# A change to a kernel

A Trainium2 kernel in Tile. Each change is traced through the code before it is run; then its result is given, and at the end why.

## The inputs

From the reference program:

~~~python
D_MODEL = 1024
BATCH = 1
SEQ = 1024
DEPTH = 1
EXPAND = 2
D_MIX = EXPAND * D_MODEL
RET_WIDTH = D_MIX // 2
MLA_WIDTH = D_MIX - RET_WIDTH
RET_V_DIM = 128
RET_QK_DIM = 64
RET_HEADS = RET_WIDTH // RET_V_DIM
MLA_V = 128
MLA_NOPE = 64
MLA_ROPE = 32
MLA_HEADS = MLA_WIDTH // MLA_V
Q_LORA = 384
KV_LORA = 256
CHUNK = 128
Q_BLOCK = 128
ROPE_BASE = 10000.0
EPS = 1e-6
SPLIT_SIZES = (
    RET_HEADS * RET_QK_DIM,
    RET_HEADS * RET_QK_DIM,
    RET_WIDTH,
    RET_WIDTH,
    Q_LORA,
    KV_LORA,
    MLA_ROPE,
    MLA_WIDTH,
)
D_IN = sum(SPLIT_SIZES)
kernel_name = "hybrid_retention_mla_block"
_drawn_inputs = setup_inputs
def setup_inputs(seed: int = 0) -> dict:
    key = jax.random.key(seed)
    ks = jax.random.split(key, 24)
    f32 = jnp.float32
    def nrm(k, shape, scale):
        return jax.random.normal(k, shape, f32) * scale
    def gain(k, shape):
        return 1.0 + 0.02 * jax.random.normal(k, shape, f32)
    x = jax.random.normal(ks[0], (BATCH, SEQ, D_MODEL), f32)
    c = jax.random.normal(ks[1], (BATCH, D_MODEL), f32)
    offsets = jax.random.randint(ks[2], (BATCH, 1), 0, 4096, dtype=jnp.int32)
    positions = jnp.arange(SEQ, dtype=jnp.int32)[None, :] + offsets
    heads = np.arange(RET_HEADS, dtype=np.float32)
    base_logit = jnp.asarray(np.log(2.0 ** (5.0 + heads) - 1.0), f32)
    return {
        "x": x,
        "c": c,
        "positions": positions,
        "norm_w": gain(ks[3], (D_MODEL,)),
        "w_ada": nrm(ks[4], (D_MODEL, 3 * D_MODEL), 0.2 * D_MODEL ** -0.5),
        "b_ada": nrm(ks[5], (3 * D_MODEL,), 0.02),
        "w_in": nrm(ks[6], (D_MODEL, D_IN), D_MODEL ** -0.5),
        "ret_decay_logit_fwd": base_logit + 0.1 * jax.random.normal(ks[7], (RET_HEADS,), f32),
        "ret_decay_logit_bwd": base_logit + 0.1 * jax.random.normal(ks[8], (RET_HEADS,), f32),
        "ret_gn_w": gain(ks[9], (RET_HEADS, RET_V_DIM)),
        "q_norm_w": gain(ks[10], (Q_LORA,)),
        "w_uq": nrm(ks[11], (Q_LORA, MLA_HEADS * (MLA_NOPE + MLA_ROPE)), Q_LORA ** -0.5),
        "kv_norm_w": gain(ks[12], (KV_LORA,)),
        "w_ukv": nrm(ks[13], (KV_LORA, MLA_HEADS * (MLA_NOPE + MLA_V)), KV_LORA ** -0.5),
        "qn_nope_w": gain(ks[14], (MLA_NOPE,)),
        "qn_rope_w": gain(ks[15], (MLA_ROPE,)),
        "kn_nope_w": gain(ks[16], (MLA_NOPE,)),
        "kn_rope_w": gain(ks[17], (MLA_ROPE,)),
        "mla_out_norm_w": gain(ks[18], (MLA_WIDTH,)),
        "w_out": nrm(ks[19], (D_MIX, D_MODEL), D_MIX ** -0.5),
    }
def setup_inputs(seed=0):
    import zlib
    import numpy as np
    out = dict(_drawn_inputs(seed))
    spreads = {}
    factors = {'norm_w': 8.0,
     'b_ada': 3.923,
     'ret_gn_w': 8.0,
     'q_norm_w': 8.0,
     'kv_norm_w': 8.0,
     'qn_nope_w': 8.0,
     'qn_rope_w': 8.0,
     'kn_nope_w': 8.0,
     'kn_rope_w': 8.0,
     'mla_out_norm_w': 8.0}
    for name, (base, spread) in spreads.items():
        noise = np.random.default_rng([zlib.crc32(name.encode()), seed]).standard_normal(out[name].shape)
        drawn = base * np.exp(spread * noise) if base else spread * noise
        out[name] = __import__('jax').numpy.asarray(drawn.astype(out[name].dtype))
    for name, factor in factors.items():
        out[name] = (out[name] * factor).astype(out[name].dtype)
    return out
~~~

## The kernel

This version passes the check below.

~~~python
from contextlib import ExitStack
import numpy as np
import concourse.bass as bass
import concourse.tile as tile
from concourse import mybir
from concourse.masks import make_identity
F32 = mybir.dt.float32
F32R = mybir.dt.float32r
I32 = mybir.dt.int32
AF = mybir.ActivationFunctionType
ALU = mybir.AluOpType
AX = mybir.AxisListType
PSUM = bass.MemoryType.PSUM
DRAM = bass.MemoryType.DRAM
P = 128
D = 1024
S = 1024
KT = D // P
NT = S // P
H = 8
QL = 384
KL = 256
EPS = 1e-6
MAGIC = 12582912.0
def body(tc, I, O):
    nc = tc.nc
    V, A, G, T, SY = nc.vector, nc.scalar, nc.gpsimd, nc.tensor, nc.sync
    top = ExitStack()
    const = top.enter_context(tc.tile_pool(name="const", bufs=1))
    dram = top.enter_context(tc.tile_pool(name="dram", bufs=1, space=DRAM))
    def ctile(name, cols, dt=F32):
        return const.tile([P, cols], dt, name=name, tag=name)
    sm_in = ctile("small", SMALL_N)
    SY.dma_start(out=sm_in, in_=I["small"])
    pos_i = ctile("pos", NT, I32)
    A.dma_start(out=pos_i, in_=I["pos"])
    (c_sb, nw, bada, lgt, gnw, qnw, kvnw, qk96, rw, monw, rowc, invf, rel) = (
        sm_in[:, o:o + n] for o, n in SMALL.values())
    rel = rel.rearrange("p (a b) -> p a b", a=3)
    ident = ctile("ident", P)
    make_identity(nc, ident)
    ones = ctile("ones", 1)
    V.memset(ones, 1.0)
    neghalf = ctile("neghalf", 24)
    V.memset(neghalf, -0.5)
    epst = ctile("epst", 24)
    V.memset(epst, EPS)
    def rstd(out, ms, n):
        e = const.tile([P, 24], F32, name="rs_e", tag="rs_e", bufs=3)
        G.tensor_tensor(out=e[:, :n], in0=ms, in1=epst[:, :n], op=ALU.add)
        G.tensor_tensor(out=out, in0=e[:, :n], in1=neghalf[:, :n], op=ALU.pow)
    def mm3(out, lh, ll, rh, rl, first, last, **kw):
        T.matmul(out, lh, rh, start=first, stop=False, **kw)
        T.matmul(out, lh, rl, start=False, stop=False, **kw)
        T.matmul(out, ll, rh, start=False, stop=last, **kw)
    p_lat = None
    s_h = ExitStack()
    s_ring = ExitStack()
    p_h = s_h.enter_context(tc.tile_pool(name="ph", bufs=1, side="left", reuse_waits="tile"))
    p_ring = s_ring.enter_context(tc.tile_pool(name="ring", bufs=7, side="right", reuse_waits="tile"))
    def split(raw, shape, tag_h="wh", tag_l="wl", pool=None):
        pool = pool or p_ring
        n = raw.shape[1]
        hi = pool.tile([P, n], F32R, name=tag_h, tag=tag_h)
        lo = pool.tile([P, n], F32R, name=tag_l, tag=tag_l)
        A.copy(out=hi, in_=raw)
        G.tensor_tensor(out=lo, in0=raw, in1=hi, op=ALU.subtract)
        return hi.rearrange(*shape[0], **shape[1]), lo.rearrange(*shape[0], **shape[1])
    def wpage(src, n, k, pool=None, tag="wr", bufs=2):
        raw = (pool or p_ring).tile([P, n], F32, name="wr", tag=tag, bufs=bufs)
        SY.dma_start(out=raw, in_=src)
        return split(raw, (("p (k n) -> p k n",), {"k": k}))
    ps1 = ExitStack()
    pp = ps1.enter_context(tc.tile_pool(name="ps1", bufs=1, space=PSUM, reuse_waits="tile"))
    def acc(n=512):
        return pp.tile([P, n], F32, name="acc", tag="acc", bufs=NACC)
    def sm(n=512):
        return pp.tile([P, n], F32, name="sm", tag="sm", bufs=8 - NACC)
    hh = [p_h.tile([P, S], F32R, name=f"hh{k}", tag=f"hh{k}") for k in range(KT)]
    hl = [p_h.tile([P, S], F32R, name=f"hl{k}", tag=f"hl{k}") for k in range(KT)]
    modg = ctile("modg", KT)
    s_w = [None] * KT
    ts_ = lambda t: slice(t * P, (t + 1) * P)
    rts = ExitStack()
    p_rc = rts.enter_context(tc.tile_pool(name="rc", bufs=1, side="left", reuse_waits="tile"))
    st = ExitStack()
    p_st = st.enter_context(tc.tile_pool(name="start", bufs=1, side="left", reuse_waits="tile"))
    sc_col = ctile("sc_col", KT)
    A.activation(sc_col, c_sb, AF.Silu)
    sc = p_ring.tile([P, D], F32, name="sc", tag="wr", bufs=2)
    def bcast_row(dst, r):
        for half in range(2):
            ps = sm()
            for q in range(4):
                t = half * 4 + q
                T.matmul(ps[:, ts_(q)], r[:, t:t + 1].broadcast_to([P, P]), ident, start=True, stop=True)
            A.copy(out=dst[:, half * 512:(half + 1) * 512], in_=ps)
    bcast_row(sc, sc_col)
    xn = p_st.tile([P, KT, S], F32, name="xn", tag="xn")
    r_x = ctile("r_x", NT)
    msq = ctile("msq", NT)
    def wa_tile(f, pool, tag, bufs):
        wa = pool.tile([P, D], F32, name="wa", tag=tag, bufs=bufs)
        SY.dma_start(out=wa, in_=I["w_ada"][f])
        return wa
    ld = {}
    def load(*what):
        for kind, n in what:
            if kind == "s" or kind == "b":
                ld[kind, n] = wa_tile(n + (KT if kind == "s" else 0), p_st, "xw", XW)
            else:
                t_ = p_st.tile([P, D], F32, name="x", tag="xw", bufs=XW)
                SY.dma_start(out=t_, in_=I["x"][ts_(n)] if kind == "x" else I["w_ret"][0][n])
                ld[kind, n] = t_
    def x_tile(t, bank):
        x_ = ld["x", t]
        A.activation(xn[:, :, ts_(t)], x_.rearrange("p (a b) -> p a b", b=P), AF.Square, accum_out=msq[:, t:t + 1])
        V.tensor_scalar(out=msq[:, t:t + 1], in0=msq[:, t:t + 1], scalar1=1.0 / D, scalar2=EPS, op0=ALU.mult, op1=ALU.add)
        G.tensor_tensor(out=r_x[:, t:t + 1], in0=msq[:, t:t + 1], in1=neghalf[:, 0:1], op=ALU.pow)
        V.tensor_scalar(out=x_, in0=x_, scalar1=r_x[:, t:t + 1], scalar2=None, op0=ALU.mult)
        for z in range(2):
            ps = bank()
            for q in range(4):
                T.transpose(ps[:, ts_(q)], x_[:, ts_(4 * z + q)], ident)
            dst, src = xn[:, 4 * z:4 * z + 4, ts_(t)], ps.rearrange("p (a b) -> p a b", a=4)
            if z == 0:
                A.copy(out=dst, in_=src)
            else:
                V.tensor_copy(out=dst, in_=src)
    b1s = {}
    def modulation(k):
        wa_s, wa_b = ld["s", k], ld["b", k]
        mp = p_st.tile([P, 2], F32, name="mp", tag="mp", bufs=3)
        V.scalar_tensor_tensor(out=wa_s, in0=wa_s, scalar=1.0, in1=sc, op0=ALU.mult, op1=ALU.mult,
                               accum_out=mp[:, 0:1])
        if k < KV0:
            V.scalar_tensor_tensor(out=wa_b, in0=wa_b, scalar=1.0, in1=sc, op0=ALU.mult, op1=ALU.mult,
                                   accum_out=mp[:, 1:2])
        else:
            G.tensor_tensor(out=wa_b, in0=wa_b, in1=sc, op=ALU.mult)
            A.activation(wa_b, wa_b, AF.Copy, accum_out=mp[:, 1:2])
        b1 = p_st.tile([P, 3], F32, name="b1", tag="b1", bufs=3)
        V.tensor_scalar(out=b1[:, 0:1], in0=mp[:, 0:1], scalar1=bada[:, KT + k:KT + k + 1], scalar2=1.0,
                        op0=ALU.add, op1=ALU.add)
        V.tensor_tensor(out=b1[:, 1:2], in0=b1[:, 0:1], in1=nw[:, k:k + 1], op=ALU.mult)
        V.tensor_tensor(out=b1[:, 2:3], in0=mp[:, 1:2], in1=bada[:, k:k + 1], op=ALU.add)
        b1s[k] = b1
    def features(k, half):
        sl = slice(half * 512, half * 512 + 512)
        V.tensor_scalar(out=xn[:, k, sl], in0=xn[:, k, sl], scalar1=b1s[k][:, 1:2], scalar2=b1s[k][:, 2:3],
                        op0=ALU.mult, op1=ALU.add)
        A.copy(out=hh[k][:, sl], in_=xn[:, k, sl])
        V.tensor_tensor(out=hl[k][:, sl], in0=xn[:, k, sl], in1=hh[k][:, sl], op=ALU.subtract)
    w0, acc0 = [], []
    def w_page(j):
        w0.append(split(ld["w", j], (("p (k n) -> p k n",), {"k": 2})))
    def products(k, lo, hi):
        wh, wl = w0[k // 2]
        for t in range(lo, hi):
            mm3(acc0[t], hh[k][:, ts_(t)], hl[k][:, ts_(t)], wh[:, k % 2], wl[:, k % 2], k == 0, k == KT - 1)
    load(*(("x", t) for t in range(4)), ("s", 0), ("b", 0), ("w", 0), ("x", 4))
    nxt = [("s", 1), ("b", 1), ("x", 5), ("x", 6)]
    for t in range(4):
        x_tile(t, acc)
        load(nxt[t])
    modulation(0)
    load(("x", 7), ("s", 2))
    w_page(0)
    load(("b", 2))
    acc0 += [acc() for _ in range(4)]
    features(0, 0)
    products(0, 0, 4)
    x_tile(4, sm)
    load(("w", 1))
    modulation(1)
    load(("s", 3), ("b", 3))
    features(1, 0)
    products(1, 0, 4)
    for t in range(5, NT):
        x_tile(t, sm)
        load((("s", 4), ("b", 4), ("w", 2))[t - 5])
    acc0 += [sm() for _ in range(NB0 - 4)]
    for k in range(2):
        features(k, 1)
        products(k, 4, NB0)
    for k in range(2, KT):
        modulation(k)
        if k < KT - 3:
            load(("s", k + 3), ("b", k + 3))
        if k % 2 == 0:
            w_page(k // 2)
            if k == 4:
                load(("w", 3))
        for half in range(2):
            features(k, half)
        products(k, 0, NB0)
    lg = ctile("lg", 16)
    lt = [ctile(f"lt{i}", 16) for i in range(5)]
    V.scalar_tensor_tensor(out=lt[0], in0=lgt, scalar=-1.0, in1=lgt, op0=ALU.mult, op1=ALU.max)
    A.activation(lt[1], lt[0], AF.Exp, scale=-1.0)
    V.tensor_scalar(out=lt[2], in0=lt[1], scalar1=2.0, scalar2=None, op0=ALU.add)
    V.reciprocal(out=lt[2], in_=lt[2])
    V.tensor_tensor(out=lt[1], in0=lt[1], in1=lt[2], op=ALU.mult)
    V.tensor_tensor(out=lt[2], in0=lt[1], in1=lt[1], op=ALU.mult)
    V.memset(lt[3], 1.0 / 17.0)
    for m in (15, 13, 11, 9, 7, 5, 3, 1):
        V.tensor_tensor(out=lt[3], in0=lt[3], in1=lt[2], op=ALU.mult)
        V.tensor_scalar(out=lt[3], in0=lt[3], scalar1=1.0 / m, scalar2=None, op0=ALU.add)
    V.tensor_tensor(out=lt[3], in0=lt[3], in1=lt[1], op=ALU.mult)
    V.tensor_scalar(out=lt[4], in0=lgt, scalar1=0.0, scalar2=None, op0=ALU.min)
    V.scalar_tensor_tensor(out=lg, in0=lt[3], scalar=-2.0, in1=lt[4], op0=ALU.mult, op1=ALU.add)
    lgs = ctile("lgs", H)
    V.tensor_copy(out=lgs[0:64], in_=lg[0:64, 0:8])
    V.tensor_copy(out=lgs[64:128], in_=lg[64:128, 8:16])
    gch = ctile("gch", H)
    A.activation(gch, lgs, AF.Exp, scale=128.0)
    kfac = const.tile([P, H, 2], F32, name="kfac", tag="kfac")
    A.activation(kfac[:, :, 0], lg[:, 0:8], AF.Exp, scale=rowc[:, 0:1])
    A.activation(kfac[:, :, 1], lg[:, 8:16], AF.Exp, scale=rowc[:, 1:2])
    V.tensor_scalar(out=kfac, in0=kfac, scalar1=0.125, scalar2=None, op0=ALU.mult)
    qfac = p_rc.tile([P, H, P], F32, name="qfac", tag="qfac")
    mask = p_rc.tile([P, H, P], F32, name="mask", tag="mask")
    for h in range(H):
        A.activation(qfac[:, h], rel[:, 2], AF.Exp, scale=lgs[:, h:h + 1])
        mt = p_st.tile([P, P], F32, name="mt", tag="mt", bufs=2)
        m2 = p_st.tile([P, P], F32, name="m2", tag="m2", bufs=1)
        G.tensor_scalar(out=mt, in0=rel[:, 1], scalar1=lg[:, 8 + h:9 + h], scalar2=0.0, op0=ALU.mult, op1=ALU.add)
        G.tensor_scalar(out=m2, in0=rel[:, 0], scalar1=lg[:, h:h + 1], scalar2=0.0, op0=ALU.mult, op1=ALU.add)
        G.tensor_tensor(out=mt, in0=mt, in1=m2, op=ALU.add)
        A.activation(mask[:, h], mt, AF.Exp)
    V.tensor_scalar(out=mask, in0=mask, scalar1=0.125, scalar2=None, op0=ALU.mult)
    Cr = const.tile([P, NT, 32], F32, name="Cr", tag="Cr")
    Sr = const.tile([P, NT, 32], F32, name="Sr", tag="Sr")
    posf = ctile("posf", NT)
    V.tensor_copy(out=posf, in_=pos_i)
    rtmp = p_st.tile([P, 4, NT, 32], F32, name="rtmp", tag="xw", bufs=XW)
    ang, nn, nh, yy = (rtmp[:, j] for j in range(4))
    for t in range(NT):
        V.tensor_scalar(out=ang[:, t], in0=invf, scalar1=posf[:, t:t + 1], scalar2=None, op0=ALU.mult)
    def rnd(out, in_, scale, magic):
        V.tensor_scalar(out=out, in0=in_, scalar1=scale, scalar2=magic, op0=ALU.mult, op1=ALU.add)
        V.tensor_scalar(out=out, in0=out, scalar1=-magic, scalar2=None, op0=ALU.add)
    def axpy(n, cst):
        V.scalar_tensor_tensor(out=yy, in0=n, scalar=-cst, in1=yy, op0=ALU.mult, op1=ALU.add)
    rnd(nn, ang, float(np.float32(1 / (2 * np.pi))), MAGIC)
    rnd(nh, nn, 1.0, MAGIC * 4096.0)
    V.tensor_tensor(out=nn, in0=nn, in1=nh, op=ALU.subtract)
    rest, parts = TWO_PI, []
    for bits in (9, 21, 33):
        cst = np.floor(rest * 2.0 ** bits) / 2.0 ** bits
        parts.append(float(cst))
        rest -= cst
    parts.append(float(np.float32(rest)))
    V.tensor_copy(out=yy, in_=ang)
    for cst in parts:
        axpy(nh, cst)
        axpy(nn, cst)
    rnd(nn, yy, float(np.float32(1 / (2 * np.pi))), MAGIC)
    two_hi = float(np.float32(TWO_PI))
    axpy(nn, two_hi)
    axpy(nn, TWO_PI - two_hi)
    V.tensor_scalar(out=yy, in0=yy, scalar1=PI_IN, scalar2=-PI_IN, op0=ALU.min, op1=ALU.max)
    A.activation(Sr, yy, AF.Sin)
    V.scalar_tensor_tensor(out=nn, in0=yy, scalar=-1.0, in1=yy, op0=ALU.mult, op1=ALU.max)
    V.tensor_scalar(out=nn, in0=nn, scalar1=-1.0, scalar2=HALF_PI, op0=ALU.mult, op1=ALU.add)
    A.activation(Cr, nn, AF.Sin)
    st.close()
    p_ret = rts.enter_context(tc.tile_pool(name="ret", bufs=1, side="left", reuse_waits="tile"))
    retD = dram.tile([H, P, S], F32, name="retD")
    mgD = dram.tile([H, P, S], F32, name="mgD")
    rbuf = [p_ret.tile([P, 8, 64], F32, name=f"rb{i}", tag=f"rb{i}") for i in range(2)]
    for b_ in rbuf:
        G.memset(b_, 0.0)
    for g in range(4):
        w = w0 if g == 0 else [wpage(I["w_ret"][g][j], 1024, 2) for j in range(4)]
        vv = []
        ST = p_ret.tile([P, NT, 2, P], F32, name="ST", tag="ST")
        sT = [None] * NT
        qdT = [None] * NT
        for t in range(NT):
            if g == 0 and t < NB0:
                ps = acc0[t]
            else:
                ps = acc()
                for k in range(KT):
                    wh, wl = w[k // 2]
                    mm3(ps, hh[k][:, ts_(t)], hl[k][:, ts_(t)], wh[:, k % 2], wl[:, k % 2], k == 0, k == KT - 1)
            v_ = p_ret.tile([P, 2, P], F32, name="v", tag="v", bufs=9)
            A.copy(out=v_.rearrange("p h d -> p (h d)"), in_=ps[:, 256:512])
            vv.append(v_)
            xq = ps[:, 0:256].rearrange("p (a d) -> p a d", d=32)
            t1 = p_ret.tile([P, 4, 2, 32], F32, name="t1", tag="t1", bufs=2)
            t2 = p_ret.tile([P, 4, 2, 32], F32, name="t2", tag="t2", bufs=2)
            V.tensor_tensor(out=t1.rearrange("p a b d -> p (a b) d"), in0=xq,
                            in1=Cr[:, t:t + 1].broadcast_to([P, 8, 32]), op=ALU.mult)
            V.tensor_tensor(out=t2.rearrange("p a b d -> p (a b) d"), in0=xq,
                            in1=Sr[:, t:t + 1].broadcast_to([P, 8, 32]), op=ALU.mult)
            r_ = rbuf[t % 2]
            rv = r_.rearrange("p (a z) d -> p a z d", z=2)[:, :, 0].rearrange("p a (b d) -> p a b d", b=2)
            G.tensor_tensor(out=rv[:, :, 0], in0=t1[:, :, 0], in1=t2[:, :, 1], op=ALU.subtract)
            G.tensor_tensor(out=rv[:, :, 1], in0=t1[:, :, 1], in1=t2[:, :, 0], op=ALU.add)
            V.tensor_copy(out=r_[:, 1:4:2], in_=r_[:, 0:4:2])
            kd = p_ret.tile([P, 2, 2, 64], F32, name="kd", tag="kd", bufs=2)
            for h in range(2):
                for d in range(2):
                    V.tensor_scalar(out=kd[:, h, d], in0=r_[:, 4 + 2 * h],
                                    scalar1=kfac[:, 2 * g + h, d:d + 1], scalar2=None, op0=ALU.mult)
            tp = sm(512)
            for a in range(4):
                T.transpose(tp[:, ts_(a)], r_[:, 2 * a:2 * a + 2].rearrange("p a b -> p (a b)"), ident)
            qkT_ = p_ret.tile([P, 4, P], F32, name="qkT", tag="qkT", bufs=2)
            A.copy(out=qkT_.rearrange("p a b -> p (a b)"), in_=tp)
            qdT_ = p_ret.tile([P, 2, P], F32, name="qdT", tag="qdT", bufs=8)
            V.tensor_tensor(out=qdT_, in0=tp[:, 0:256].rearrange("p (a b) -> p a b", a=2),
                            in1=qfac[:, 2 * g:2 * g + 2], op=ALU.mult)
            scp = sm(256)
            for h in range(2):
                T.matmul(scp[:, ts_(h)], qkT_[:, 2 + h], qkT_[:, h], start=True, stop=True)
            sT_ = p_ret.tile([P, 2, P], F32, name="sT", tag="sT", bufs=8)
            V.tensor_tensor(out=sT_, in0=scp.rearrange("p (h d) -> p h d", h=2), in1=mask[:, 2 * g:2 * g + 2],
                            op=ALU.mult)
            sT[t], qdT[t] = sT_, qdT_
            kv = sm(256)
            for h in range(2):
                T.matmul(kv[:, ts_(h)], kd[:, h].rearrange("p a b -> p (a b)"), v_[:, h], start=True, stop=True)
            kvv = kv.rearrange("p (h d) -> p h d", h=2)
            if t < NT - 1:
                if t == 0:
                    V.tensor_copy(out=ST[0:64, 1], in_=kvv[0:64])
                else:
                    for h in range(2):
                        V.scalar_tensor_tensor(out=ST[0:64, t + 1, h], in0=ST[0:64, t, h],
                                               scalar=gch[0:64, 2 * g + h:2 * g + h + 1], in1=kvv[0:64, h],
                                               op0=ALU.mult, op1=ALU.add)
            if t > 0:
                A.copy(out=ST[64:128, t - 1], in_=kvv[64:128])
        for t in range(NT - 2, 0, -1):
            for h in range(2):
                V.scalar_tensor_tensor(out=ST[64:128, t - 1, h], in0=ST[64:128, t, h],
                                       scalar=gch[64:128, 2 * g + h:2 * g + h + 1], in1=ST[64:128, t - 1, h],
                                       op0=ALU.mult, op1=ALU.add)
        wg = [wpage(I["w_rg"][g][j], 1024, 4) for j in range(2)]
        sg = p_ret.tile([P, 2, S], F32, name="sg", tag="sg")
        for h in range(2):
            for half in range(2):
                ps = acc()
                for k in range(KT):
                    wh, wl = wg[k // 4]
                    rh = hh[k][:, half * 512:half * 512 + 512]
                    rl = hl[k][:, half * 512:half * 512 + 512]
                    mm3(ps, wh[:, k % 4, ts_(h)], wl[:, k % 4, ts_(h)], rh, rl, k == 0, k == KT - 1)
                A.activation(sg[:, h, half * 512:half * 512 + 512], ps, AF.Silu)
        for half in range(2):
            mv = p_ret.tile([P, 4, 2, 2], F32, name="mv", tag="mv", bufs=2)
            ob = []
            for q in range(4):
                t = half * 4 + q
                op = sm(256)
                lo, hi = (64, 128) if t == 0 else (0, 64) if t == NT - 1 else (0, 128)
                for h in range(2):
                    T.matmul(op[:, ts_(h)], sT[t][:, h], vv[t][:, h], start=True, stop=False)
                    T.matmul(op[:, ts_(h)], qdT[t][lo:hi, h], ST[lo:hi, t, h], start=False, stop=True)
                o_ = p_ret.tile([P, 2, P], F32, name="o", tag="o", bufs=5)
                A.copy(out=o_.rearrange("p h d -> p (h d)"), in_=op)
                for h in range(2):
                    bs = p_ret.tile([P, 6], F32, name="bs", tag="bs", bufs=4)
                    V.bn_stats(out=bs, in_=o_[:, h])
                    V.bn_aggr(out=mv[:, q, h], in_=bs)
                ob.append(o_)
            rst = p_ret.tile([P, 4, 2], F32, name="rst", tag="rst", bufs=2)
            rstd(rst.rearrange("p a b -> p (a b)"), mv[:, :, :, 1].rearrange("p a b -> p (a b)"), 8)
            for q in range(4):
                for h in range(2):
                    V.tensor_scalar(out=ob[q][:, h], in0=ob[q][:, h], scalar1=mv[:, q, h, 0:1],
                                    scalar2=rst[:, q, h:h + 1], op0=ALU.subtract, op1=ALU.mult)
            for h in range(2):
                tp = sm()
                for q in range(4):
                    T.transpose(tp[:, ts_(q)], ob[q][:, h], ident)
                ro = p_ret.tile([P, 512], F32, name="ro", tag="ro", bufs=2)
                V.scalar_tensor_tensor(out=ro, in0=tp, scalar=gnw[:, 2 * g + h:2 * g + h + 1],
                                       in1=sg[:, h, half * 512:half * 512 + 512], op0=ALU.mult, op1=ALU.mult)
                SY.dma_start(out=retD[2 * g + h, :, half * 512:half * 512 + 512], in_=ro)
                if "dbg_ret" in O:
                    SY.dma_start(out=O["dbg_ret"][2 * g + h, :, half * 512:half * 512 + 512], in_=ro)
    def mla_gate(n, pool, tag):
        wg = [wpage(I["w_mg"][n][j], 1024, 4) for j in range(2)]
        for h in range(2):
            for half in range(2):
                ps = acc()
                sl = slice(half * 512, half * 512 + 512)
                for k in range(KT):
                    wh, wl = wg[k // 4]
                    mm3(ps, wh[:, k % 4, ts_(h)], wl[:, k % 4, ts_(h)], hh[k][:, sl], hl[k][:, sl],
                        k == 0, k == KT - 1)
                mo = pool.tile([P, 512], F32, name=tag, tag=tag, bufs=2)
                A.activation(mo, ps, AF.Silu)
                A.dma_start(out=mgD[2 * n + h, :, sl], in_=mo)
    for n in range(MG0):
        mla_gate(n, p_ret, "qkT")
    rts.close()
    s_ck, s_cq = ExitStack(), ExitStack()
    p_ck = s_ck.enter_context(tc.tile_pool(name="latk", bufs=1, side="right", reuse_waits="tile"))
    p_lat = s_cq.enter_context(tc.tile_pool(name="latq", bufs=1, side="right", reuse_waits="tile"))
    lw = ExitStack()
    p_lw = lw.enter_context(tc.tile_pool(name="latw", bufs=1, side="right", reuse_waits="tile"))
    cqh = [p_lat.tile([P, S], F32R, name=f"cqh{j}", tag=f"cqh{j}") for j in range(3)]
    cql = [p_lat.tile([P, S], F32R, name=f"cql{j}", tag=f"cql{j}") for j in range(3)]
    ckh = [p_ck.tile([P, S], F32R, name=f"ckh{j}", tag=f"ckh{j}") for j in range(2)]
    ckl = [p_ck.tile([P, S], F32R, name=f"ckl{j}", tag=f"ckl{j}") for j in range(2)]
    mtab = {}
    for i, (nm, tab) in enumerate((("Cq", Cr), ("Sq", Sr), ("Ck", Cr), ("Sk", Sr))):
        m = p_lat.tile([P, NT, 2, 16], F32, name=nm, tag=nm)
        w_ = rw[:, 32 * (i // 2):32 * (i // 2) + 32].rearrange("p (a d) -> p a d", a=2)
        V.tensor_tensor(out=m, in0=tab[:, :, 0:32:2].unsqueeze(2).broadcast_to([P, NT, 2, 16]),
                        in1=w_.unsqueeze(1).broadcast_to([P, NT, 2, 16]), op=ALU.mult)
        mtab[nm] = m
    krp = p_lat.tile([P, NT, 2, 16], F32, name="krp", tag="krp")
    def mla_rope(out, x, Ct, St, n, pool):
        t1 = pool.tile([P, n, 2, 16], F32, name=f"rp1_{n}", tag=f"rp1_{n}", bufs=2)
        t2 = pool.tile([P, n, 2, 16], F32, name=f"rp2_{n}", tag=f"rp2_{n}", bufs=2)
        V.tensor_tensor(out=t1, in0=x, in1=Ct.unsqueeze(1).broadcast_to([P, n, 2, 16]), op=ALU.mult)
        V.tensor_tensor(out=t2, in0=x, in1=St.unsqueeze(1).broadcast_to([P, n, 2, 16]), op=ALU.mult)
        G.tensor_tensor(out=out[:, :, 0], in0=t1[:, :, 0], in1=t2[:, :, 1], op=ALU.subtract)
        G.tensor_tensor(out=out[:, :, 1], in0=t1[:, :, 1], in1=t2[:, :, 0], op=ALU.add)
    def gate_column():
        sc2 = p_lw.tile([P, D], F32, name="sc2", tag="sc2")
        bcast_row(sc2, sc_col)
        for k in range(KT):
            wa = wa_tile(16 + k, p_lw, "wa", 1)
            V.scalar_tensor_tensor(out=wa, in0=wa, scalar=1.0, in1=sc2, op0=ALU.mult, op1=ALU.mult,
                                   accum_out=modg[:, k:k + 1])
        V.tensor_tensor(out=modg, in0=modg, in1=bada[:, 16:24], op=ALU.add)
    for unit in range(2):
        if unit == 1:
            gate_column()
        nm, parts_, his, los, wts = (("w_cq", ((0, 384),), cqh, cql, qnw),
                                     ("w_ckv", ((0, 256), (256, 288)), ckh, ckl, kvnw))[unit]
        n = parts_[-1][1]
        w = [wpage(I[nm][j], 2 * n, 2) for j in range(4)]
        for half in range(2):
            nrm = []
            for q in range(4):
                t = half * 4 + q
                ps = acc(n)
                for k in range(KT):
                    wh, wl = w[k // 2]
                    mm3(ps, hh[k][:, ts_(t)], hl[k][:, ts_(t)], wh[:, k % 2], wl[:, k % 2], k == 0, k == KT - 1)
                np_ = len(parts_)
                ss = p_lw.tile([P, 2], F32, name="ss", tag="ss", bufs=2)
                for i, (c0, c1) in enumerate(parts_):
                    jk = p_lw.tile([P, 384], F32, name="jk", tag="jk", bufs=1)
                    A.activation(jk[:, :c1 - c0], ps[:, c0:c1], AF.Square, accum_out=ss[:, i:i + 1])
                    V.tensor_scalar(out=ss[:, i:i + 1], in0=ss[:, i:i + 1], scalar1=1.0 / (c1 - c0), scalar2=EPS,
                                    op0=ALU.mult, op1=ALU.add)
                rr = p_lw.tile([P, 2], F32, name="rr", tag="rr", bufs=2)
                G.tensor_tensor(out=rr[:, :np_], in0=ss[:, :np_], in1=neghalf[:, :np_], op=ALU.pow)
                a_ = p_lw.tile([P, 384], F32, name="cn", tag="cn", bufs=6)
                for i, (c0, c1) in enumerate(parts_):
                    V.tensor_scalar(out=a_[:, c0:c1], in0=ps[:, c0:c1], scalar1=rr[:, i:i + 1], scalar2=None,
                                    op0=ALU.mult)
                if unit == 1:
                    mla_rope(krp[:, t:t + 1], a_[:, 256:288].rearrange("p (n a d) -> p n a d", n=1, a=2),
                             mtab["Ck"][:, t], mtab["Sk"][:, t], 1, p_lw)
                nrm.append(a_)
            for j in range(len(his)):
                tp = sm()
                for q in range(4):
                    T.transpose(tp[:, ts_(q)], nrm[q][:, ts_(j)], ident)
                sl = slice(half * 512, half * 512 + 512)
                A.activation(his[j][:, sl], tp, AF.Copy, scale=wts[:, j:j + 1])
                V.scalar_tensor_tensor(out=los[j][:, sl], in0=tp, scalar=wts[:, j:j + 1], in1=his[j][:, sl],
                                       op0=ALU.mult, op1=ALU.subtract)
    for n in range(MG0, 4):
        mla_gate(n, p_lat, "mo")
    lw.close()
    xyD = dram.tile([KT, P, S], F32, name="xyD")
    so = ExitStack()
    p_o = so.enter_context(tc.tile_pool(name="reto", bufs=1, side="right", reuse_waits="tile"))
    ohl = [[p_o.tile([P, S], F32R, name=f"o{n}{k}", tag=f"o{n}{k}") for n in "hl"] for k in range(2)]
    raws = [p_o.tile([P, S], F32, name="wro", tag="wro", bufs=2) for _ in range(2)]
    s_h.close()
    p_o2 = so.enter_context(tc.tile_pool(name="reto2", bufs=1, side="left", reuse_waits="tile"))
    ohl += [[p_o2.tile([P, S], F32R, name=f"o{n}{k}", tag=f"o{n}{k}") for n in "hl"] for k in range(2, KT)]
    oh, ol = zip(*ohl)
    for k in range(KT):
        raw = raws[k] if k < 2 else p_o.tile([P, S], F32, name="wro", tag="wro", bufs=2)
        SY.dma_start(out=raw, in_=retD[k])
        A.copy(out=oh[k], in_=raw)
        eng = V if k % 2 == 0 else G
        eng.tensor_tensor(out=ol[k], in0=raw, in1=oh[k], op=ALU.subtract)
    for f in range(KT):
        wh, wl = wpage(I["w_out"][f][0], 1024, KT)
        for z in range(2):
            sl = slice(z * 512, z * 512 + 512)
            ps = acc() if z == 0 else sm()
            for k in range(KT):
                mm3(ps, wh[:, k], wl[:, k], oh[k][:, sl], ol[k][:, sl], k == 0, k == KT - 1)
            xt = p_o2.tile([P, 512], F32, name="xt", tag="xt", bufs=4)
            SY.dma_start(out=xt, in_=I["xT"][f][:, sl])
            V.scalar_tensor_tensor(out=xt, in0=ps, scalar=modg[:, f:f + 1], in1=xt, op0=ALU.mult, op1=ALU.add)
            A.dma_start(out=xyD[f][:, sl], in_=xt)
    wuq = [wpage(I["w_uq"][j], 768, 1) for j in range(3)]
    wkv = [[None, None], [None, None]]
    for z in range(2):
        for j in range(2):
            wkv[j][z] = wpage(I["w_ukv"][j][z], 768, 1)
    so.close()
    s_v, s_qk, s_uw = ExitStack(), ExitStack(), ExitStack()
    p_v = s_v.enter_context(tc.tile_pool(name="pv", bufs=1, side="left", reuse_waits="tile"))
    p_qk = s_qk.enter_context(tc.tile_pool(name="pqk", bufs=1, side="left", reuse_waits="tile"))
    p_uw = s_uw.enter_context(tc.tile_pool(name="uw", bufs=1, side="left", reuse_waits="tile"))
    vall = p_v.tile([P, H, S], F32, name="vall", tag="vall")
    sqa = p_v.tile([P, S], F32, name="sqa", tag="sqa")
    q4 = [p_qk.tile([P, 4, H, 96], F32, name=f"q4{i}", tag=f"q4{i}") for i in range(2)]
    k4 = [p_qk.tile([P, 4, H, 96], F32, name=f"k4{i}", tag=f"k4{i}") for i in range(2)]
    qs = [q4[t // 4][:, t % 4] for t in range(NT)]
    ks = [k4[t // 4][:, t % 4] for t in range(NT)]
    for t in range(NT):
        ss = p_uw.tile([P, 24], F32, name="ss2", tag="ss2", bufs=2)
        for z in range(2):
            ps = acc(384)
            for j in range(3):
                wh, wl = wuq[j]
                c_ = slice(384 * z, 384 * z + 384)
                mm3(ps, cqh[j][:, ts_(t)], cql[j][:, ts_(t)], wh[:, 0, c_], wl[:, 0, c_], j == 0, j == 2)
            hs = slice(4 * z, 4 * z + 4)
            pv_ = ps.rearrange("p (h d) -> p h d", h=4)
            A.copy(out=qs[t][:, hs], in_=pv_)
            sq = p_ring.tile([P, 4, 96], F32, name="sq2", tag="wr", bufs=2)
            A.activation(sq, pv_, AF.Square, scale=0.125)
            V.tensor_reduce(out=ss[:, hs], in_=sq[:, :, 0:64], op=ALU.add, axis=AX.X)
            V.tensor_reduce(out=ss[:, 16 + 4 * z:20 + 4 * z], in_=sq[:, :, 64:96], op=ALU.add, axis=AX.X)
        ps = acc()
        for j in range(2):
            wh, wl = wkv[j][0]
            mm3(ps, ckh[j][:, ts_(t)], ckl[j][:, ts_(t)], wh[:, 0, 0:512], wl[:, 0, 0:512], j == 0, j == 1)
        pk = ps.rearrange("p (h d) -> p h d", h=8)
        A.copy(out=ks[t][:, :, 0:64], in_=pk)
        sq = p_ring.tile([P, H, 64], F32, name="sq3", tag="wr", bufs=2)
        A.activation(sq, pk, AF.Square, scale=0.125)
        V.tensor_reduce(out=ss[:, 8:16], in_=sq, op=ALU.add, axis=AX.X)
        V.tensor_scalar(out=ss[:, 0:16], in0=ss[:, 0:16], scalar1=EPS, scalar2=None, op0=ALU.add)
        V.tensor_scalar(out=ss[:, 16:24], in0=ss[:, 16:24], scalar1=2.0, scalar2=EPS, op0=ALU.mult, op1=ALU.add)
        rr = p_uw.tile([P, 24], F32, name="rr2", tag="rr2", bufs=2)
        G.tensor_tensor(out=rr, in0=ss, in1=neghalf, op=ALU.pow)
        if t == NT - 1:
            A.activation(ctile("warm", 1), rr[:, 0:1], AF.Exp, scale=0.0)
        for x_, r0, n in ((qs[t][:, :, 0:64], 0, 64), (qs[t][:, :, 64:96], 16, 32), (ks[t][:, :, 0:64], 8, 64)):
            V.tensor_tensor(out=x_, in0=x_, in1=rr[:, r0:r0 + 8].unsqueeze(2).broadcast_to([P, 8, n]), op=ALU.mult)
        qr = qs[t][:, :, 64:96].rearrange("p h (a d) -> p h a d", a=2)
        mla_rope(qr, qr, mtab["Cq"][:, t], mtab["Sq"][:, t], 8, p_uw)
        A.copy(out=ks[t][:, :, 64:96], in_=krp[:, t].rearrange("p a d -> p (a d)").unsqueeze(1).broadcast_to([P, 8, 32]))
    s_uw.close()
    s_cq.close()
    s_hd = ExitStack()
    p_hd = s_hd.enter_context(tc.tile_pool(name="hd", bufs=2, side="left", reuse_waits="tile"))
    sc_ = 96.0 ** -0.5
    def hd_pair(nm):
        return (p_hd.tile([P, S], F32R, name=nm + "h", tag=nm + "h"), p_hd.tile([P, S], F32R, name=nm + "l", tag=nm + "l"))
    def prep(h, bank):
        ops = {}
        def tr(nm, src, col, half):
            def go():
                if half == 0:
                    ops[nm] = hd_pair(nm)
                hi, lo = ops[nm]
                tp = bank()
                for q in range(4):
                    T.transpose(tp[0:96, ts_(q)], src[half * 4 + q][:, h], ident)
                sl = slice(half * 512, half * 512 + 512)
                A.activation(hi[0:96, sl], tp[0:96], AF.Copy, scale=qk96[0:96, col:col + 1])
                V.scalar_tensor_tensor(out=lo[0:96, sl], in0=tp[0:96], scalar=qk96[0:96, col:col + 1],
                                       in1=hi[0:96, sl], op0=ALU.mult, op1=ALU.subtract)
            return go
        def vsplit():
            vh = p_at.tile([P, S], F32R, name="vh", tag="vh", bufs=2)
            vl = p_at.tile([P, S], F32R, name="vl", tag="vl", bufs=2)
            A.copy(out=vh, in_=vall[:, h])
            G.tensor_tensor(out=vl, in0=vall[:, h], in1=vh, op=ALU.subtract)
            ops["v"] = (vh, vl)
        return ops, [tr("k", ks, 1, 0), tr("k", ks, 1, 1), tr("q", qs, 0, 0), tr("q", qs, 0, 1), vsplit]
    cur, todo = prep(0, sm)
    for p_ in todo[:4]:
        p_()
    for z, c0, n, h0 in ((0, 512, 256, 0), (1, 0, 512, 2), (1, 512, 256, 6)):
        for t in range(NT):
            ps = acc(n)
            for j in range(2):
                wh, wl = wkv[j][z]
                mm3(ps, ckh[j][:, ts_(t)], ckl[j][:, ts_(t)], wh[:, 0, c0:c0 + n], wl[:, 0, c0:c0 + n], j == 0, j == 1)
            A.copy(out=vall[:, h0:h0 + n // P, ts_(t)], in_=ps.rearrange("p (h d) -> p h d", d=P))
    s_ck.close()
    s_ring.close()
    ps1.close()
    at = ExitStack()
    p_at = at.enter_context(tc.tile_pool(name="att", bufs=1, side="right", reuse_waits="tile"))
    pps = at.enter_context(tc.tile_pool(name="ps2", bufs=2, space=PSUM, reuse_waits="tile"))
    todo[4]()
    def pt_bank():
        return pps.tile([P, 512], F32, name="pt", tag="pt", bufs=PT)
    def scores(ops, i):
        (qh, ql), (kh, kl) = ops["q"], ops["k"]
        sp = pps.tile([P, S], F32, name="sp", tag="sp")
        for half in range(2):
            sl = slice(half * 512, half * 512 + 512)
            mm3(sp[:, sl], qh[0:96, ts_(i)], ql[0:96, ts_(i)], kh[0:96, sl], kl[0:96, sl], True, True)
        st_ = p_at.tile([P, 4], F32, name="st", tag="st", bufs=4)
        V.tensor_reduce(out=st_[:, 0:1], in_=sp, op=ALU.max, axis=AX.X)
        V.tensor_scalar(out=st_[:, 1:2], in0=st_[:, 0:1], scalar1=-sc_, scalar2=None, op0=ALU.mult)
        pr = p_at.tile([P, S], F32, name="pr", tag="pr", bufs=2 + SKEW)
        A.activation(pr, sp, AF.Exp, bias=st_[:, 1:2], scale=sc_, accum_out=st_[:, 2:3])
        V.reciprocal(out=st_[:, 3:4], in_=st_[:, 2:3])
        G.tensor_scalar(out=pr, in0=pr, scalar1=st_[:, 3:4], scalar2=0.0, op0=ALU.mult, op1=ALU.add)
        return pr
    pbuf = {}
    def turn(pr, i):
        if i % 2 == 0:
            pbuf["h"] = [p_at.tile([P, 4, 256], F32R, name="ph", tag="ph", bufs=4) for _ in range(2)]
            pbuf["l"] = [p_at.tile([P, 4, 256], F32R, name="pl", tag="pl", bufs=4) for _ in range(2)]
        ph, pl = pbuf["h"], pbuf["l"]
        c_ = slice((i % 2) * P, (i % 2) * P + P)
        for half in range(2):
            tp = pt_bank()
            for q in range(4):
                T.transpose(tp[:, ts_(q)], pr[:, ts_(half * 4 + q)], ident)
            tv = tp.rearrange("p (a b) -> p a b", a=4)
            A.copy(out=ph[half][:, :, c_], in_=tv)
            V.tensor_tensor(out=pl[half][:, :, c_], in0=tv, in1=ph[half][:, :, c_], op=ALU.subtract)
    def values(ops, h, i):
        vh, vl = ops["v"]
        ph, pl = pbuf["h"], pbuf["l"]
        po = pps.tile([P, 256], F32, name="po", tag="po", bufs=PO)
        for j in range(NT):
            mm3(po, vh[:, ts_(j)], vl[:, ts_(j)], ph[j // 4][:, j % 4], pl[j // 4][:, j % 4], j == 0, j == NT - 1)
        sl = slice(256 * (i // 2), 256 * (i // 2) + 256)
        if h < H - 1:
            A.copy(out=vall[:, h, sl], in_=po)
            return
        sq = p_at.tile([P, 256], F32, name="sqh", tag="sqh", bufs=2)
        A.activation(sq, po, AF.Square)
        V.scalar_tensor_tensor(out=vall[:, h, sl], in0=po, scalar=monw[:, h:h + 1], in1=last["mg"][:, sl],
                               op0=ALU.mult, op1=ALU.mult)
        hi, lo = last["uh"]
        A.copy(out=hi[:, sl], in_=vall[:, h, sl])
        V.tensor_tensor(out=lo[:, sl], in0=vall[:, h, sl], in1=hi[:, sl], op=ALU.subtract)
        V.tensor_tensor(out=sqa[:, sl], in0=sqa[:, sl], in1=sq, op=ALU.add)
    def head_end(h):
        if h == 0:
            A.activation(sqa, vall[:, h], AF.Square)
        elif h < H - 1:
            sq = p_at.tile([P, S], F32, name="sqh", tag="sqh", bufs=2)
            G.tensor_tensor(out=sq, in0=vall[:, h], in1=vall[:, h], op=ALU.mult)
            G.tensor_tensor(out=sqa, in0=sqa, in1=sq, op=ALU.add)
        if h < H - 1:
            mg = p_at.tile([P, S], F32, name="mg", tag="mg", bufs=2)
            SY.dma_start(out=mg, in_=mgD[h])
            V.tensor_scalar(out=mg, in0=mg, scalar1=monw[:, h:h + 1], scalar2=None, op0=ALU.mult)
            G.tensor_tensor(out=vall[:, h], in0=vall[:, h], in1=mg, op=ALU.mult)
    uh, w3, last = {}, {}, {}
    def usplit(h, hi, lo, eng):
        def go():
            A.copy(out=hi, in_=vall[:, h])
            eng.tensor_tensor(out=lo, in0=vall[:, h], in1=hi, op=ALU.subtract)
            uh[h] = (hi, lo)
        return go
    def w3page(f):
        def go():
            raw = p_at.tile([P, D], F32, name="mg", tag="mg", bufs=2)
            SY.dma_start(out=raw, in_=I["w_out"][f][1])
            hi, lo = w3h[:, f % 3], w3l[:, f % 3]
            A.copy(out=hi, in_=raw)
            G.tensor_tensor(out=lo, in0=raw, in1=hi, op=ALU.subtract)
            w3[f] = (hi, lo)
        return go
    def last_begin():
        last["mg"] = p_at.tile([P, S], F32, name="mg", tag="mg", bufs=2)
        SY.dma_start(out=last["mg"], in_=mgD[H - 1])
    heads, queue = {0: cur}, []
    for n in range(H * NT + SKEW):
        h, i = divmod(n, NT)
        if n < H * NT:
            if i == 0 and h + 1 < H:
                heads[h + 1], todo = prep(h + 1, pt_bank)
            elif i == 0:
                u3h = p_qk.tile([P, 3, S], F32R, name="u3h", tag="q40")
                u3l = p_qk.tile([P, 3, S], F32R, name="u3l", tag="q41")
                w3h = p_qk.tile([P, 3, D], F32R, name="w3h", tag="k40")
                w3l = p_qk.tile([P, 3, D], F32R, name="w3l", tag="k41")
                todo = [w3page(0), usplit(0, *hd_pair("k"), G), usplit(1, *hd_pair("q"), V), w3page(1),
                        usplit(2, u3h[:, 0], u3l[:, 0], V), usplit(3, u3h[:, 1], u3l[:, 1], G)]
                last_begin()
                uh[H - 1] = last["uh"] = (u3h[:, 2], u3l[:, 2])
            pr = scores(heads[h], i)
        if n >= SKEW:
            lh, li, lp = queue.pop(0)
            turn(lp, li)
            if li % 2:
                values(heads[lh], lh, li)
            if li == NT - 1:
                head_end(lh)
        if n < H * NT:
            if 1 <= i <= len(todo):
                todo[i - 1]()
            queue.append((h, i, pr))
    usplit(4, p_at.tile([P, S], F32R, name="vh", tag="vh", bufs=2), p_at.tile([P, S], F32R, name="vl", tag="vl", bufs=2), V)()
    usplit(5, *hd_pair("k"), G)()
    usplit(6, *hd_pair("q"), V)()
    rb3 = sqa
    def branch_norm():
        ssq = pps.tile([P, 256], F32, name="po", tag="po", bufs=PO)
        for t in range(NT):
            T.matmul(ssq[:, t:t + 1], sqa[:, ts_(t)], ones, start=True, stop=True)
        ms3 = ctile("ms3", NT)
        V.tensor_scalar(out=ms3, in0=ssq[:, 0:NT], scalar1=1.0 / 1024, scalar2=EPS, op0=ALU.mult, op1=ALU.add)
        r3 = ctile("r3", NT)
        G.tensor_tensor(out=r3, in0=ms3, in1=neghalf[:, :NT], op=ALU.pow)
        for z in range(2):
            ps = pt_bank()
            for q in range(4):
                t = 4 * z + q
                T.matmul(ps[:, ts_(q)], r3[:, t:t + 1].broadcast_to([P, P]), ident, start=True, stop=True)
            A.copy(out=rb3[:, z * 512:z * 512 + 512], in_=ps)
    for f in range(KT):
        if f + 2 < KT:
            w3page(f + 2)()
        hi, lo = w3[f]
        if f == KT - 1:
            out = [pt_bank()[:, 0:256] for _ in range(3)] + [pps.tile([P, 256], F32, name="po", tag="po", bufs=PO)]
        elif f % 3 == 2:
            out = [pt_bank(), pt_bank()]
        else:
            ys = pps.tile([P, S], F32, name="sp", tag="sp")
            out = [ys[:, 0:512], ys[:, 512:1024]]
        n = S // len(out)
        cols = [slice(c, c + n) for c in range(0, S, n)]
        for y, sl in zip(out, cols):
            for k in range(H):
                uh_, ul_ = uh[k]
                mm3(y, hi[:, ts_(k)], lo[:, ts_(k)], uh_[:, sl], ul_[:, sl], k == 0, k == H - 1)
        if f == 0:
            branch_norm()
        for y, sl in zip(out, cols):
            xt = p_at.tile([P, n], F32, name="pl", tag="pl", bufs=4)
            SY.dma_start(out=xt, in_=xyD[f][:, sl])
            yt = p_at.tile([P, n], F32, name="pr", tag="pr", bufs=2 + SKEW)
            V.tensor_tensor(out=yt, in0=y, in1=rb3[:, sl], op=ALU.mult)
            V.scalar_tensor_tensor(out=xt, in0=yt, scalar=modg[:, f:f + 1], in1=xt, op0=ALU.mult, op1=ALU.add)
            SY.dma_start(out=O["out"][ts_(f), sl], in_=xt)
    at.close()
    s_hd.close()
    s_qk.close()
    s_v.close()
    top.close()
SMALL, SMALL_N = {}, 0
for _n, _w in (("c", KT), ("norm_w", KT), ("b_ada", 24), ("logits", 16), ("gn_w", H), ("q_norm_w", 3), ("kv_norm_w", 2),
               ("qk96", 2), ("rope_w", 64), ("mla_out_norm_w", H), ("rowc", 8), ("invf", 32), ("rel", 3 * P)):
    SMALL[_n] = (SMALL_N, _w)
    SMALL_N += _w
PT, PO, SKEW = 3, 1, 2
NB0, NACC, XW, KV0 = 6, 4, 8, 2
MG0 = 2
TWO_PI = 2 * np.pi
PI_IN = 3.1415925
HALF_PI = float(np.float32(np.pi / 2))
def layout(x, c, positions, norm_w, w_ada, b_ada, w_in, ret_decay_logit_fwd, ret_decay_logit_bwd, ret_gn_w,
           q_norm_w, w_uq, kv_norm_w, w_ukv, qn_nope_w, qn_rope_w, kn_nope_w, kn_rope_w, mla_out_norm_w, w_out):
    col = lambda a: np.ascontiguousarray(a.reshape(-1, P).T)
    i = np.arange(P, dtype=np.float32)
    a = {}
    a["x"] = x[0]
    a["xT"] = x[0].T.reshape(KT, P, S)
    a["c"] = col(c[0])
    a["pos"] = col(positions[0])
    a["norm_w"] = col(norm_w)
    a["b_ada"] = col(b_ada)
    a["w_ada"] = w_ada.T.reshape(24, P, D)
    a["logits"] = np.broadcast_to(np.concatenate([ret_decay_logit_fwd, ret_decay_logit_bwd]), (P, 16))
    a["gn_w"] = ret_gn_w.T
    a["q_norm_w"] = col(q_norm_w)
    a["kv_norm_w"] = col(kv_norm_w)
    one = np.ones(32, np.float32)
    a["qk96"] = np.stack([np.concatenate([qn_nope_w, one, one]), np.concatenate([kn_nope_w, one, one])], 1)
    a["rope_w"] = np.broadcast_to(np.concatenate([qn_rope_w, kn_rope_w]), (P, 64))
    a["mla_out_norm_w"] = col(mla_out_norm_w)
    rowc = np.zeros((P, 8), np.float32)
    rowc[:, 0] = 127 - i
    rowc[:, 1] = i
    rowc[:, 2:5] = 1.0 / QL, 1.0 / KL, 1.0 / 32
    a["rowc"] = rowc
    a["invf"] = np.broadcast_to((10000.0 ** (-np.arange(0, 64, 2) / 64.0)).astype(np.float32), (P, 32))
    rel = np.zeros((P, 3, P), np.float32)
    rel[:, 0] = np.maximum(i[None] - i[:, None], 0)
    rel[:, 1] = np.maximum(i[:, None] - i[None], 0)
    rel[:64, 2] = i + 1
    rel[64:, 2] = 128 - i
    a["rel"] = rel.reshape(P, 3 * P)
    a["small"] = np.concatenate([a.pop(n) for n in SMALL], 1)
    q, k, v, g = (w_in[:, s:e] for s, e in ((0, 512), (512, 1024), (1024, 2048), (2048, 3072)))
    cq, ckv, mg = w_in[:, 3072:3456], w_in[:, 3456:3744], w_in[:, 3744:]
    grp = [np.concatenate([q[:, 128 * n:128 * n + 128], k[:, 128 * n:128 * n + 128], v[:, 256 * n:256 * n + 256]], 1)
           for n in range(4)]
    page = lambda m, n: m.reshape(D // (n * P), n, P, -1).transpose(0, 2, 1, 3).reshape(D // (n * P), P, -1)
    a["w_ret"] = np.stack([page(m, 2) for m in grp])
    a["w_rg"] = np.stack([page(g[:, 256 * n:256 * n + 256], 4) for n in range(4)])
    a["w_mg"] = np.stack([page(mg[:, 256 * n:256 * n + 256], 4) for n in range(4)])
    a["w_cq"] = page(cq, 2)
    a["w_ckv"] = page(ckv, 2)
    a["w_uq"] = w_uq.reshape(3, P, 768)
    kv = w_ukv.reshape(KL, H, 192)
    kv = np.concatenate([kv[:, :, :64].reshape(KL, 512), kv[:, :, 64:].reshape(KL, 1024)], 1)
    a["w_ukv"] = kv.reshape(2, P, 2, 768).transpose(0, 2, 1, 3)
    a["w_out"] = w_out.reshape(2, KT, P, KT, P).transpose(3, 0, 2, 1, 4).reshape(KT, 2, P, D)
    return {n: np.ascontiguousarray(m) for n, m in a.items()}
def kernel(**inputs):
    import concourse.bacc as bacc
    from concourse.bass_utils import run_bass_kernel_spmd
    arrays = layout(**{n: np.asarray(a) for n, a in inputs.items()})
    nc = bacc.Bacc("TRN2", target_bir_lowering=False, num_devices=1)
    ins = {n: nc.dram_tensor(n, a.shape, mybir.dt.from_np(a.dtype), kind="ExternalInput").ap()
           for n, a in arrays.items()}
    outs = {"out": nc.dram_tensor("out", (D, S), F32, kind="ExternalOutput").ap()}
    with tile.TileContext(nc, schedule_with_timeline_sim=True) as tc:
        body(tc, ins, outs)
    r = run_bass_kernel_spmd(nc, [arrays], core_ids=[0])
    return np.ascontiguousarray(r.results[0]["out"].T)[None]
~~~

## The check

Each version is built for the chip and then run in the instruction-level simulator with its race detector on. The run must end, and the outputs must be finite and agree with the reference within bounds. A version can fail by a data race, a semaphore race, a deadlock, NaN or inf, wrong values, a read of memory that it has not written, or a refusal by the build. The simulator fills memory that was never written with NaN and refuses most reads of bytes that still belong to an earlier tile. Tile gives a tile its slot at its first write; tiles of one tag take their slots in the order in which the code first writes them, while other ready work may be reordered; a deadlock over slots is found when the kernel is built. The race detector takes semaphore waits and drains, with what follows from them, as order. Queue order serves between TensorE's matmuls and transposes, except in the row-tile case below; on another engine it does not order a compute instruction's write after an earlier compute instruction's read, whatever the distance. It also counts as data races, when nothing orders them, two engines on one PSUM bank and 32-partition quadrant, reads included; two matmuls from different row tiles of one tiling mode into one bank and quadrant; and two Pool instructions in which different Q7 cores both read or both write the same 16 partitions, the cores being counted from each operand's start partition. A wait on an engine's compute instruction covers its earlier compute instructions. Most reads of SBUF or PSUM bytes last written under another tensor's name are refused, padding included.

## Change 1, to the kernel above

~~~diff
--- before.py
+++ after.py
@@ -87,7 +87,7 @@
     p_st = st.enter_context(tc.tile_pool(name="start", bufs=1, side="left", reuse_waits="tile"))
     sc_col = ctile("sc_col", KT)
     A.activation(sc_col, c_sb, AF.Silu)
-    sc = p_ring.tile([P, D], F32, name="sc", tag="wr", bufs=2)
+    sc = p_ring.tile([P, D], F32, name="sc", tag="wh")
     def bcast_row(dst, r):
         for half in range(2):
             ps = sm()
@@ -106,12 +106,15 @@
     ld = {}
     def load(*what):
         for kind, n in what:
-            if kind == "s" or kind == "b":
-                ld[kind, n] = wa_tile(n + (KT if kind == "s" else 0), p_st, "xw", XW)
+            src = {"s": I["w_ada"][KT + n], "b": I["w_ada"][n], "x": I["x"][ts_(n)], "w": I["w_ret"][0][n % 4]}[kind]
+            if kind == "w":
+                t_ = p_ring.tile([P, D], F32, name="wr", tag="wr", bufs=2)
+            elif kind == "x" and n in WLX:
+                t_ = p_ring.tile([P, D], F32, name="xl", tag="wl")
             else:
                 t_ = p_st.tile([P, D], F32, name="x", tag="xw", bufs=XW)
-                SY.dma_start(out=t_, in_=I["x"][ts_(n)] if kind == "x" else I["w_ret"][0][n])
-                ld[kind, n] = t_
+            SY.dma_start(out=t_, in_=src)
+            ld[kind, n] = t_
     def x_tile(t, bank):
         x_ = ld["x", t]
         A.activation(xn[:, :, ts_(t)], x_.rearrange("p (a b) -> p a b", b=P), AF.Square, accum_out=msq[:, t:t + 1])
@@ -158,42 +161,46 @@
         wh, wl = w0[k // 2]
         for t in range(lo, hi):
             mm3(acc0[t], hh[k][:, ts_(t)], hl[k][:, ts_(t)], wh[:, k % 2], wl[:, k % 2], k == 0, k == KT - 1)
-    load(*(("x", t) for t in range(4)), ("s", 0), ("b", 0), ("w", 0), ("x", 4))
-    nxt = [("s", 1), ("b", 1), ("x", 5), ("x", 6)]
+    load(*(("x", t) for t in range(4)), ("s", 0), ("b", 0), ("w", 0), ("s", 1), ("b", 1), ("x", 4), ("x", 5))
+    nxt = (("s", 2), ("b", 2), ("x", 6), ("w", 1))
     for t in range(4):
         x_tile(t, acc)
         load(nxt[t])
     modulation(0)
-    load(("x", 7), ("s", 2))
+    load(("x", 7), ("s", 3))
     w_page(0)
-    load(("b", 2))
     acc0 += [acc() for _ in range(4)]
     features(0, 0)
     products(0, 0, 4)
-    x_tile(4, sm)
-    load(("w", 1))
     modulation(1)
-    load(("s", 3), ("b", 3))
+    load(("b", 3))
     features(1, 0)
     products(1, 0, 4)
-    for t in range(5, NT):
-        x_tile(t, sm)
-        load((("s", 4), ("b", 4), ("w", 2))[t - 5])
-    acc0 += [sm() for _ in range(NB0 - 4)]
-    for k in range(2):
+    x_tile(4, sm)
+    x_tile(5, sm)
+    load(("s", 4), ("b", 4))
+    modulation(2)
+    load(("s", 5), ("b", 5))
+    w_page(1)
+    load(("w", 2))
+    features(2, 0)
+    products(2, 0, 4)
+    x_tile(6, sm)
+    x_tile(7, sm)
+    load(("s", 6), ("b", 6))
+    acc0 += [sm() for _ in range(4)]
+    for k in range(3):
         features(k, 1)
-        products(k, 4, NB0)
-    for k in range(2, KT):
+        products(k, 4, 8)
+    for k in range(3, KT):
         modulation(k)
-        if k < KT - 3:
-            load(("s", k + 3), ("b", k + 3))
+        if k == 3:
+            load(("s", 7), ("b", 7), ("w", 3))
         if k % 2 == 0:
             w_page(k // 2)
-            if k == 4:
-                load(("w", 3))
         for half in range(2):
             features(k, half)
-        products(k, 0, NB0)
+        products(k, 0, 8)
     lg = ctile("lg", 16)
     lt = [ctile(f"lt{i}", 16) for i in range(5)]
     V.scalar_tensor_tensor(out=lt[0], in0=lgt, scalar=-1.0, in1=lgt, op0=ALU.mult, op1=ALU.max)
@@ -235,8 +242,8 @@
     V.tensor_copy(out=posf, in_=pos_i)
     rtmp = p_st.tile([P, 4, NT, 32], F32, name="rtmp", tag="xw", bufs=XW)
     ang, nn, nh, yy = (rtmp[:, j] for j in range(4))
-    for t in range(NT):
-        V.tensor_scalar(out=ang[:, t], in0=invf, scalar1=posf[:, t:t + 1], scalar2=None, op0=ALU.mult)
+    V.tensor_tensor(out=ang, in0=invf.unsqueeze(1).broadcast_to([P, NT, 32]),
+                    in1=posf.unsqueeze(2).broadcast_to([P, NT, 32]), op=ALU.mult)
     def rnd(out, in_, scale, magic):
         V.tensor_scalar(out=out, in0=in_, scalar1=scale, scalar2=magic, op0=ALU.mult, op1=ALU.add)
         V.tensor_scalar(out=out, in0=out, scalar1=-magic, scalar2=None, op0=ALU.add)
@@ -758,7 +765,8 @@
     SMALL[_n] = (SMALL_N, _w)
     SMALL_N += _w
 PT, PO, SKEW = 3, 1, 2
-NB0, NACC, XW, KV0 = 6, 4, 8, 2
+NB0, NACC, XW, KV0 = 8, 4, 8, 2
+WLX = (4, 5, 6)
 MG0 = 2
 TWO_PI = 2 * np.pi
 PI_IN = 3.1415925
~~~

### Trace

1. Hunks in order.
- `sc` moves from tag `wr` (2 slots) to tag `wh` (7 slots) of `p_ring`.
- `load` now puts "w" pages in ring tag `wr`, x tiles in `WLX` in ring tag `wl`, and the rest in `xw` (8 slots).
- The start schedule is rewritten. `modulation(1)` moves ahead of `x_tile(4)`, feature 2 joins the early half, `acc0` takes four `sm` banks, and the products run over 8 tiles.
- The angle loop becomes one broadcast `tensor_tensor` on VectorE.
- `NB0` goes from 6 to 8, and `WLX = (4, 5, 6)` is added. `NACC` stays 4, so `sm` has 8 - 4 = 4 banks.

2. Does `sc` in `wh` starve the weight pages? `wh` holds `sc` plus the four hi pages of group 0, which is 5 of 7. `wl` holds x4, x5, x6 plus four lo pages, exactly 7 of 7. Each of these tiles is [P, 1024] of 4 bytes, the size that `split` already gives those tags, so no slot grows. Group 1 pages come after the last reader of `sc`, `modulation(7)`. Both tags have room.

3. Are there enough `wr` slots? w0 and w1 fill the two. w2 is loaded after `w_page(0)` and `w_page(1)`. w3 is loaded after `modulation(3)` and takes the slot of w1, whose readers are in `w_page(1)`. Every release comes earlier in the code than the load that needs it.

4. Tag `xw`, by hand.
- First fill: x0, x1, x2, x3, s0, b0, s1, b1, which is 8 of 8.
- s2 follows `x_tile(0)` and b2 follows `x_tile(1)`. x7 and s3 take the places of x2 and x3. b3 uses a slot that `modulation(0)` frees.
- s4 and b4 use b0's slot and one that `modulation(1)` frees; s5 and b5 follow `modulation(2)`.
- At s6 and b6 the live set is s3 to s6 and b3 to b6, 8 tiles, since `x_tile(7)` has released x7. s7 and b7 follow `modulation(3)`, which frees s3 and b3.
No load here waits on anything written later in the code.

5. Can the three `b1` slots hold out? `features(0..2, 1)` read `b1s[0]`, `b1s[1]` and `b1s[2]` after `modulation(2)`. The fourth `b1` is first written in `modulation(3)`, after those readers. Three slots are exactly enough. `mp` is read inside its own modulation.

6. The new angle instruction reads `invf` as [P, 1, 32] broadcast and `posf` as [P, 8, 1] broadcast, both in SBUF, and writes `ang` of [P, 8, 32]. `posf` is written just above by `V.tensor_copy`. The products are those of the per-row loop, and the operands are legal for VectorE.

7. PSUM in the start phase. `x_tile(0..3, acc)` uses the four `acc` banks in turn, and then `acc0[0..3]` takes all four. `bcast_row` and `x_tile(4..7, sm)` pass through the four `sm` banks and release each after its copy. Then `acc0 += [sm() for _ in range(4)]`, first written by `products(0, 4, 8)`, takes every `sm` bank. The accumulations run to `products(7, 0, 8)`. Up to there nothing asks for a ninth bank.

8. Who releases those four `sm` banks? Only the group-0 loop does, through `if g == 0 and t < NB0: ps = acc0[t]`. The readers of `acc0[4]` are the `v_` copy and the `t1` and `t2` multiplies of trip t = 4. `acc0[5..7]` are read in trips 5 to 7.

9. Trip t = 0 already asks for one: `tp = sm(512)`, first written by the four transposes of `r_`. All four slots belong to `acc0[4..7]`, so those transposes must follow the readers of at least one of trips 4 to 7. With `NB0 = 6` only two `sm` banks were held and two stayed free, so the question did not arise.

10. Could the readers of trip 4 be scheduled ahead of trip 0's transposes? The `v` tile has 9 slots, so the copy can. The multiplies write `t1` and `t2`, which have `bufs=2`.
- `t1` of trips 0 and 1 get the two slots. The GpSimd combines of trips 0 and 1 read them and write `rbuf[0]` and `rbuf[1]`, which releases them.
- `t1` of trips 2 and 3 then get the slots.
- `t1` of trip 4 needs the slot of trip 2 or of trip 3; to free that of trip 2, the GpSimd instructions of trip 2 must read it. They write `rv`, a view of `rbuf[2 % 2] = rbuf[0]`.
- `rbuf[0]` is still to be read by trip 0's `T.transpose(tp[:, ts_(a)], r_[:, 2 * a:2 * a + 2]...)`. Those reads cover the same columns, so the write of trip 2 must follow them.

11. The circle closes. Trip 0's transposes wait for an `sm` slot. That slot waits for the multiplies of trip 4, which wait for the `t1` slot of trip 2. Its readers wait to overwrite `rbuf[0]`, which waits for trip 0's transposes.

12. Does another of the four banks escape? `acc0[5]` needs `t1` of trip 5, hence that of trip 3, whose combine overwrites `rbuf[1]`. That must follow the trip 1 transposes into the `tp` of trip 1, and this `sm` tile is first written after trip 0's. `acc0[6]` and `acc0[7]` need `t1` tiles later in the same tag order. None can be released first.

13. Is there another `tp` source? The free `acc` banks, released after trips 0 to 3, carry tag `acc`, and `tp`, `scp` and `kv` all call `sm`. `rbuf` stays at two buffers and `t1` at two, as no hunk reaches that loop. Reordering cannot help, because every edge is a slot wait, the code order of first writes within one tag, or an overwrite after a read.

14. Weighing. The start phase traces as consistent in slots, order and values. The four `sm` banks held into the retention loop form a cycle on every schedule, and it is found when slots are assigned at build, before any simulation. No earlier refusal showed up in the new operands. The forecast is a deadlock.

Verdict before the run: it deadlocks (chance of passing: 4 in 100).

### Result

The version deadlocked.

~~~text
DeadlockException: Deadlock detected!
Tile sm_789 (needed by I-790, InstMatmult from kernel.py::317) is waiting for a slot of tag 'sm' (without tag= or offset=, a tile's tag is its name) of pool 'ps1' (bufs=4); all of that tag's slots are held by sm_382, sm_383, sm_384, sm_385.
Tile t1_911 (needed by I-913, InstTensorTensor from kernel.py::301) is waiting for a slot of tag 't1' (without tag= or offset=, a tile's tag is its name) of pool 'ret' (bufs=2); all of that tag's slots are held by t1_843, t1_877.
Tile wr_2136 (needed by I-2137, InstDMACopy from kernel.py::71) is waiting for a slot of tag 'wr' (without tag= or offset=, a tile's tag is its name) of pool 'ring' (bufs=2); all of that tag's slots are held by wr_2124, wr_2130.
Tile wh_2126 (needed by I-2128, InstTensorCopy from kernel.py::66) is waiting for a slot of tag 'wh' (without tag= or offset=, a tile's tag is its name) of pool 'ring' (bufs=7); all of that tag's slots are held by wh_1336, wh_1342, wh_1348, wh_1354, wh_1841, wh_1847, wh_2120.
Tile v_1441 (needed by I-1442, InstTensorCopy from kernel.py::296) is waiting for a slot of tag 'v' (without tag= or offset=, a tile's tag is its name) of pool 'ret' (bufs=9); all of that tag's slots are held by v_1011, v_1384, v_775, v_807, v_841, v_875, v_909, v_943, v_977.
Tile acc_1593 (needed by I-1594, InstMatmult from kernel.py::53) is waiting for a slot of tag 'acc' (without tag= or offset=, a tile's tag is its name) of pool 'ps1' (bufs=4); all of that tag's slots are held by acc_1359, acc_1416, acc_1475, acc_1534.
If the tiles on a line above must be live at the same time, raise bufs= for their tag or give some of them another tag.
  line 831, in kernel: with tile.TileContext(nc, schedule_with_timeline_sim=True) as tc:
~~~

## Why change 1 failed

Another version passed the same check. Against the failing version:

~~~diff
--- before.py
+++ after.py
@@ -295,7 +295,11 @@
             v_ = p_ret.tile([P, 2, P], F32, name="v", tag="v", bufs=9)
             A.copy(out=v_.rearrange("p h d -> p (h d)"), in_=ps[:, 256:512])
             vv.append(v_)
-            xq = ps[:, 0:256].rearrange("p (a d) -> p a d", d=32)
+            xq = ps[:, 0:256]
+            if g == 0 and NACC <= t < NB0:
+                xq = p_ret.tile([P, 256], F32, name="xq", tag="o", bufs=5)
+                A.copy(out=xq, in_=ps[:, 0:256])
+            xq = xq.rearrange("p (a d) -> p a d", d=32)
             t1 = p_ret.tile([P, 4, 2, 32], F32, name="t1", tag="t1", bufs=2)
             t2 = p_ret.tile([P, 4, 2, 32], F32, name="t2", tag="t2", bufs=2)
             V.tensor_tensor(out=t1.rearrange("p a b d -> p (a b) d"), in0=xq,
~~~

With `NB0 = 8` and `acc0 += [sm() for _ in range(4)]`, the four `sm` slots are held by sm_382 to sm_385, that is `acc0[4..7]`. Only the group-0 retention loop releases them, in trips 4 to 7, after the `v` copy and the `t1` and `t2` multiplies that read `xq = ps[:, 0:256]`.

Trip 0 already asks for `tp = sm(512)`, which is sm_789. Trip 4's multiply needs t1_911, but `t1` has `bufs=2`, both held by t1_843 and t1_877 of trips 2 and 3. Trip 2's GpSimd combine must free t1_843. It writes `rbuf[0]`, which trip 0's transposes into sm_789 still have to read. The wait closes on itself. The rule is the message's slot wait, combined with overwrite-after-read order from the code. The `wr`, `wh`, `v` and `acc` lines are likely only queued behind it.

In the passing kernel `NB0 = 6` held two `sm` banks and left two free.

The repair copies columns 0:256 for `NACC <= t < NB0` into an SBUF `xq` of tag `o` with `bufs=5`. Four such tiles fit, so trips 4 to 7 can empty their banks by ScalarE copies alone, without a `t1` slot. This cures the cycle.

On a chip. The build stops while the instructions are being ordered, so no program exists and nothing reaches a chip.

The trace in hindsight. Steps 8 to 11 decided it: the four `sm` banks, the two `t1` slots and the two `rbuf` tiles form the circle. The message shows the same holders: sm_382 to sm_385 block sm_789, and t1_843 and t1_877 block t1_911. Step 12's escape routes through `acc0[5..7]` are settled by the build finding none. Recounts agree: `wl` takes 3 + 4 = 7 tiles, `xw` holds 8 at s6 and b6, and `b1` needs 3. Later work that the failing build never ran is settled only as far as the repaired version keeps those lines and passes. No step rested on a left-out line.

To carry over. When a change keeps more accumulators in a PSUM tag across a phase boundary, check that the next loop's first request of that tag can be met, or that the held banks can be emptied without slots and buffers that themselves wait on that request.
